# FFN up-projection: moving the Strassen weight-block sums from accumulating DMAs on the GpSimd queue to the Vector engine

A Trainium2 kernel in raw Bass, reviewed for correctness before it was run.

## The reference

~~~python
import math
import jax, jax.numpy as jnp
from jax import lax
import numpy as np
D_MODEL = 1024
BATCH = 1
SEQ = 128
DEPTH = 2
DEC_BATCH = 1
DEC_SEQ = 512
PAST_LEN = 128
GRID_W = 64
D_MIX = D_MODEL
D_ATTN = D_MIX // 2
D_CONV = D_MIX - D_ATTN
N_HEADS = 4
HEAD_DIM = D_ATTN // (2 * N_HEADS)
V_DIM = 2 * HEAD_DIM
CONV_W = 3
D_FF = 2816
ROPE_BASE = 10000.0
EPS = 1e-6
Q_BLOCK = 128
N_MOD = 6
D_IN = 3 * D_ATTN + 3 * D_CONV
SPLITS = (D_ATTN, 2 * D_ATTN, 3 * D_ATTN, 3 * D_ATTN + D_CONV, 3 * D_ATTN + 2 * D_CONV)
kernel_name = 'hybrid_diffattn_shortconv_dit_step'
def _rmsnorm(x, g):
    xf = x.astype(jnp.float32)
    r = lax.rsqrt(jnp.mean(xf * xf, axis=-1, keepdims=True) + EPS)
    return (xf * r).astype(x.dtype) * g
def _dwconv3(u, w):
    up = jnp.pad(u, ((0, 0), (1, 1), (0, 0)))
    return up[:, :-2] * w[0] + up[:, 1:-1] * w[1] + up[:, 2:] * w[2]
def _grid_angles(n_tok):
    rows = n_tok // GRID_W
    row = jnp.repeat(jnp.arange(rows, dtype=jnp.float32), GRID_W)
    col = jnp.tile(jnp.arange(GRID_W, dtype=jnp.float32), rows)
    n_freq = HEAD_DIM // 4
    inv = ROPE_BASE ** (-jnp.arange(n_freq, dtype=jnp.float32) / n_freq)
    return row[:, None] * inv[None], col[:, None] * inv[None]
def _rot_axis(x, ang):
    half = x.shape[-1] // 2
    cos = jnp.cos(ang)[None, :, None, None, :].astype(x.dtype)
    sin = jnp.sin(ang)[None, :, None, None, :].astype(x.dtype)
    x1, x2 = x[..., :half], x[..., half:]
    return jnp.concatenate([x1 * cos - x2 * sin, x2 * cos + x1 * sin], axis=-1)
def _rope_2d(x, ang_row, ang_col):
    h = HEAD_DIM // 2
    return jnp.concatenate([_rot_axis(x[..., :h], ang_row), _rot_axis(x[..., h:], ang_col)], axis=-1)
def _diff_attention(q, k, v, lam):
    bsz, lq = q.shape[:2]
    nb = lq // Q_BLOCK
    qb = q.reshape(bsz, nb, Q_BLOCK, N_HEADS, 2, HEAD_DIM).transpose(1, 0, 2, 3, 4, 5)
    scale = HEAD_DIM ** -0.5
    def block(qblk):
        s = jnp.einsum('bqhsd,bkhsd->bhsqk', qblk, k).astype(jnp.float32) * scale
        p = jax.nn.softmax(s, axis=-1)
        a = p[:, :, 0] - lam * p[:, :, 1]
        return jnp.einsum('bhqk,bkhe->bqhe', a.astype(v.dtype), v)
    o = lax.map(block, qb)
    return o.transpose(1, 0, 2, 3, 4).reshape(bsz, lq, N_HEADS, V_DIM)
def setup_inputs(seed: int = 0) -> dict:
    key = jax.random.key(seed)
    ks = jax.random.split(key, 24)
    f32 = jnp.float32
    nrm = lambda k, shape, s: jax.random.normal(k, shape, f32) * s
    return {
        'x_prompt': nrm(ks[0], (BATCH, SEQ, D_MODEL), 1.0),
        'x_sample': nrm(ks[1], (DEC_BATCH, DEC_SEQ, D_MODEL), 1.0),
        'cache_k': nrm(ks[2], (DEC_BATCH, DEPTH, PAST_LEN, N_HEADS, 2, HEAD_DIM), 1.0),
        'cache_v': nrm(ks[3], (DEC_BATCH, DEPTH, PAST_LEN, N_HEADS, V_DIM), 1.0),
        'c': nrm(ks[4], (DEC_BATCH, D_MODEL), 1.0),
        'c_ctx': nrm(ks[5], (D_MODEL,), 1.0),
        'w_mod': nrm(ks[6], (DEPTH, D_MODEL, N_MOD * D_MODEL), D_MODEL ** -0.5),
        'b_mod': nrm(ks[7], (DEPTH, N_MOD * D_MODEL), 0.02),
        'norm1_g': 1.0 + nrm(ks[8], (DEPTH, D_MODEL), 0.02),
        'w_in': nrm(ks[9], (DEPTH, D_MODEL, D_IN), D_MODEL ** -0.5),
        'q_norm_g': 1.0 + nrm(ks[10], (DEPTH, HEAD_DIM), 0.02),
        'k_norm_g': 1.0 + nrm(ks[11], (DEPTH, HEAD_DIM), 0.02),
        'lambda_q1': nrm(ks[12], (DEPTH, HEAD_DIM), 0.1),
        'lambda_k1': nrm(ks[13], (DEPTH, HEAD_DIM), 0.1),
        'lambda_q2': nrm(ks[14], (DEPTH, HEAD_DIM), 0.1),
        'lambda_k2': nrm(ks[15], (DEPTH, HEAD_DIM), 0.1),
        'subln_g': 1.0 + nrm(ks[16], (DEPTH, V_DIM), 0.02),
        'conv_w': nrm(ks[17], (DEPTH, CONV_W, D_CONV), CONV_W ** -0.5),
        'conv_norm_g': 1.0 + nrm(ks[18], (DEPTH, D_CONV), 0.02),
        'w_out': nrm(ks[19], (DEPTH, D_MIX, D_MODEL), D_MIX ** -0.5),
        'norm2_g': 1.0 + nrm(ks[20], (DEPTH, D_MODEL), 0.02),
        'w_up': nrm(ks[21], (DEPTH, D_MODEL, 2 * D_FF), D_MODEL ** -0.5),
        'ffn_conv_w': nrm(ks[22], (DEPTH, CONV_W, 2 * D_FF), CONV_W ** -0.5),
        'w_down': nrm(ks[23], (DEPTH, D_FF, D_MODEL), D_FF ** -0.5),
    }
def reference(x_prompt, x_sample, cache_k, cache_v, c, c_ctx, w_mod, b_mod, norm1_g, w_in,
              q_norm_g, k_norm_g, lambda_q1, lambda_k1, lambda_q2, lambda_k2, subln_g,
              conv_w, conv_norm_g, w_out, norm2_g, w_up, ffn_conv_w, w_down):
    def layer(l, x, cvec, ctx_kv, ang):
        m = (jax.nn.silu(cvec) @ w_mod[l] + b_mod[l])[..., None, :]
        sh1, sc1, g1, sh2, sc2, g2 = jnp.split(m, N_MOD, axis=-1)
        h = _rmsnorm(x, norm1_g[l]) * (1 + sc1) + sh1
        bsz, n = x.shape[:2]
        q, k, v, bg, cg, xc = jnp.split(h @ w_in[l], SPLITS, axis=-1)
        q = _rmsnorm(q.reshape(bsz, n, N_HEADS, 2, HEAD_DIM), q_norm_g[l])
        k = _rmsnorm(k.reshape(bsz, n, N_HEADS, 2, HEAD_DIM), k_norm_g[l])
        v = v.reshape(bsz, n, N_HEADS, V_DIM)
        if ang is None:
            k_all, v_all = k, v
        else:
            q = _rope_2d(q, *ang)
            k = _rope_2d(k, *ang)
            k_all = jnp.concatenate([ctx_kv[0], k], axis=1)
            v_all = jnp.concatenate([ctx_kv[1], v], axis=1)
        lam_init = 0.8 - 0.6 * math.exp(-0.3 * l)
        f = lambda a: a.astype(jnp.float32)
        lam = (jnp.exp(jnp.sum(f(lambda_q1[l]) * f(lambda_k1[l])))
               - jnp.exp(jnp.sum(f(lambda_q2[l]) * f(lambda_k2[l]))) + lam_init)
        o = _diff_attention(q, k_all, v_all, lam)
        o = (_rmsnorm(o, subln_g[l]) * (1.0 - lam_init)).reshape(bsz, n, D_ATTN)
        y = _rmsnorm(bg * _dwconv3(cg * xc, conv_w[l]), conv_norm_g[l])
        x = x + g1 * (jnp.concatenate([o, y], axis=-1) @ w_out[l])
        h2 = _rmsnorm(x, norm2_g[l]) * (1 + sc2) + sh2
        a, b = jnp.split(_dwconv3(h2 @ w_up[l], ffn_conv_w[l]), 2, axis=-1)
        x = x + g2 * ((jax.nn.silu(a) * b) @ w_down[l])
        return x, k, v
    xp = x_prompt
    ks_new, vs_new = [], []
    for l in range(DEPTH):
        xp, k_l, v_l = layer(l, xp, c_ctx, None, None)
        ks_new.append(k_l)
        vs_new.append(v_l)
    y_prompt = xp
    new_k = jnp.stack(ks_new, axis=1)
    new_v = jnp.stack(vs_new, axis=1)
    ang = _grid_angles(x_sample.shape[1])
    xs = x_sample
    for l in range(DEPTH):
        xs, _, _ = layer(l, xs, c, (cache_k[:, l], cache_v[:, l]), ang)
    y_sample = xs
    return (y_prompt, y_sample, new_k, new_v)
_drawn_inputs = setup_inputs
def setup_inputs(seed=0):
    import zlib
    import numpy as np
    out = dict(_drawn_inputs(seed))
    spreads = {}
    factors = {'norm1_g': 2.932,
     'q_norm_g': 8.0,
     'lambda_q1': 3.171,
     'lambda_q2': 4.166,
     'lambda_k2': 5.615,
     'subln_g': 6.35,
     'conv_norm_g': 5.401,
     'norm2_g': 3.163}
    for name, (base, spread) in spreads.items():
        noise = np.random.default_rng([zlib.crc32(name.encode()), seed]).standard_normal(out[name].shape)
        drawn = base * np.exp(spread * noise) if base else spread * noise
        out[name] = __import__('jax').numpy.asarray(drawn.astype(out[name].dtype))
    for name, factor in factors.items():
        out[name] = (out[name] * factor).astype(out[name].dtype)
    return out
~~~

## The kernel before

This version passed the check below.

Parts that the change does not touch are left out, as marked.

~~~python
import math
from contextlib import ExitStack
import concourse.bass as bass
import numpy as np
from concourse import mybir
F32 = mybir.dt.float32
F32R = mybir.dt.float32r
ALU = mybir.AluOpType
ACT = mybir.ActivationFunctionType
AX = mybir.AxisListType
ds = bass.ds
P = 128
D = 1024
KT = D // P
DEPTH = 2
SEQ, DEC, PAST = 128, 512, 128
NH, HD, VD = 4, 64, 128
D_ATTN = D_CONV = 512
FF = 2816
NMOD = 6
GRID_W = 64
EPS = 1e-6
SCALE = HD ** -0.5
T = 644
HALF = T // 2
C_PROMPT, C_SAMPLE = 1, 130
TOK_TILES = [C_PROMPT] + [C_SAMPLE + P * i for i in range(DEC // P)]
NT = len(TOK_TILES)
PIECES = [(C_PROMPT, SEQ, 0, C_PROMPT, 0), (C_SAMPLE, HALF - C_SAMPLE, 0, C_SAMPLE, 1),
          (HALF, C_SAMPLE + DEC - HALF, 1, 0, 1)]
TILE_CUTS = [(t, max(c0, h * HALF) - c0, min(c0 + P, (h + 1) * HALF) - max(c0, h * HALF), h, max(c0 - h * HALF, 0))
             for t, c0 in enumerate(TOK_TILES) for h in range(2) if max(c0, h * HALF) < min(c0 + P, (h + 1) * HALF)]
B_RMS = [(5, 6), (5, 6), (3, 4)]
B_SUM, C_SUM = 6, 400
N_KEY = PAST + DEC
TILE_SEQ = [0] + [1] * (DEC // P)
K_PROMPT, K_PAST, K_SAMPLE = 0, SEQ, SEQ + PAST
UC = 256
SLOT = KT * UC
QC, KH = 512, KT // 2
C_U, O_U, G_U = 6, 12, 16
N_SPLIT = 18
SPLIT_SLOT = N_SPLIT // 2
N_GATE, N_CLASSIC = FF // P, 2
CHUNKS = [6, 6, 5, 5]
CH0 = [0, 6, 12, 17]
S_LAYER = N_GATE - N_CLASSIC
BLK = KH * P
DW = 2 * P
MOD_PRE = 8
MOD_LAYER = 24
MOD_RING = MOD_LAYER - 2
RAW_SLOT = (N_SPLIT + MOD_RING) // 2
RAW_PRE = 0
MOD_PRE_G, MOD_LAYER_G = MOD_PRE // 2, MOD_LAYER // 2
NORM1, MIXN = NT * KT, 2 * 4
NORMED = NORM1 + MIXN
LAG = 3
QUAD = 32
LAST = DEPTH - 1
GAP_A = [10] * LAST + [6]
# ... lines 62 to 73 left out
ORDER = [load_order(l) for l in range(DEPTH)]
# ... lines 75 to 80 left out
BANKS = [(0, 1, 2), (3, 4, 5)]
B_GATE = [[(0, 1), (5, 6)], [(2, 3), (4, 7)]]
def chunk_of(g):
    return max(c for c in range(len(CHUNKS)) if CH0[c] <= g)
def s_gates(c):
    return range(max(CH0[c], N_CLASSIC), CH0[c] + CHUNKS[c])
def bank_set(g):
    step = sum(len(s_gates(c)) - 1 for c in range(chunk_of(g)))
    return (step + g - s_gates(chunk_of(g))[0]) % 2
def down_banks(c, m):
    last = bank_set(s_gates(c)[-1])
    other = BANKS[1 - last][0:2]
    return [other, (2, 5), BANKS[last][0:2]][m % 3]
def a22_block(g):
    return 7 - (g - s_gates(chunk_of(g))[0]) % 2
def su(l, g):
    return S_LAYER * l + g - N_CLASSIC
def loaded(l, g, b):
    if b >= 6:
        return 16 * (sum(a22_block(j) == b for j in range(N_CLASSIC, N_GATE)) * l
                     + sum(a22_block(j) == b for j in range(N_CLASSIC, g + 1)))
    return 16 * (su(l, g) + 1)
def summed(l, g):
    return 16 * (su(l, g) + 1)
def dm(l, c, m):
    return 8 * (len(CHUNKS) * l + c) + m
def dq(l, c, q):
    return 2 * (len(CHUNKS) * l + c) + q // 2
V_BMOD, V_N1, V_N2, V_CONV, V_CNG, V_SUB, V_FFN = 0, 48, 56, 64, 76, 80, 128
V_FT = 2 * FF // P
V_N = V_FFN + 3 * V_FT
ROUNDS = NH * NT
HALVES = 24
N_SMALL = 15
YT_BANKS = [6, 7, 0, 1, 3, 4, 2, 5, 6, 7]
YT_WAITS = {0: 4, 2: 6, 4: 7, NT: KT}
OT_BANKS = [2, 3, 4, 0, 1]
MOD_BANK = 7
PRE_BANKS = [7, 0, 1, 2]
# ... lines 120 to 123 left out
LAM_INIT = [0.8 - 0.6 * math.exp(-0.3 * i) for i in range(DEPTH)]
def hybrid_step(nc, x_prompt, x_sample, cache_k, cache_v, c_sample, c_ctx, w_mod, b_mod, norm1_g, w_in, q_norm_g,
# ... lines 126 to 128 left out
    with ctx:
        def sb(name, shape, dt=F32, scope=None):
            return (scope or ctx).enter_context(nc.sbuf_tensor(name, shape, dt))
        def sem(name):
            return ctx.enter_context(nc.semaphore(name))
# ... lines 134 to 214 left out
        ps = ctx.enter_context(nc.psum_tensor("ps", [P, 8, 512], F32))
# ... lines 216 to 247 left out
        nk_out = sem("nk_out")
        conv_full, cg_read, xb_read = sem("conv_full"), sem("cg_read"), sem("xb_read")
        qk_full, max_ready, exp_done, a_ready, aT_full, aT_ready, pv_full, o_read = (
            sem(s) for s in ("qk_full", "max_ready", "exp_done", "a_ready", "aT_full", "aT_ready", "pv_full",
                             "o_read"))
        orms_ready, on_ready, oT_full, oT_hi, oT_read, mix_ready = (
            sem(s) for s in ("orms_ready", "on_ready", "oT_full", "oT_hi", "oT_read", "mix_ready"))
        out_full = sem("out_full")
        xr_ready, hh2_ready, h2_ready, tsum_ready, thi_ready, t_ready = (
            sem(s) for s in ("xr_ready", "hh2_ready", "h2_ready", "tsum_ready", "thi_ready", "t_ready"))
        modx_full = sem("modx_full")
        blk_full = [sem("blk_full%d" % b) for b in range(8)]
        sum_full = {b: sem("sum_full%d" % b) for b in (1, 2, 4, 5)}
        up_hi = [sem("up_hi%d" % i) for i in range(4)]
        up_lo = [sem("up_lo%d" % i) for i in range(4)]
        dn_full, dn_hi, dn_lo = ([sem("%s%d" % (s, i)) for i in range(2)] for s in ("dn_full", "dn_hi", "dn_lo"))
        prod_done, gate_read = sem("prod_done"), sem("gate_read")
        s1_ready, p5_ready, u2_ready = sem("s1_ready"), sem("p5_ready"), sem("u2_ready")
        c11_ready, c12_ready, c21_ready, c22_ready = (sem(s) for s in ("c11_ready", "c12_ready", "c21_ready",
                                                                       "c22_ready"))
        cen_ready, taps_ready, silu_ready, gm_ready, gh_ready, g_ready = (
            sem(s) for s in ("cen_ready", "taps_ready", "silu_ready", "gm_ready", "gh_ready", "g_ready"))
        dn_done, dn_read = sem("dn_done"), sem("dn_read")
        yT_full, yT_read = sem("yT_full"), sem("yT_read")
        block = ctx.enter_context(nc.Block())
        def done(l, n):
            return 1 + l * SPLIT_SLOT + n // 2 + 1
# ... lines 275 to 284 left out
        w_mod_v = w_mod.rearrange("l (t p) n -> p (l t) n", p=P)
        @block.sync
        def _(sp):
            def load(b, src, t0, tiles, cols, width):
                hf = tiles // 2
                dst = raw[:, b, 0:tiles * width].rearrange("p (t n) -> p t n", n=width)
                for s in range(2):
                    sp.dma_start(dst[:, s * hf:(s + 1) * hf, :],
                                 src[:, ds(t0 + s * hf, hf), ds(cols, width)]).then_inc(raw_full[b], 16)
            def pre_load(u):
                dst = pre_unit(u).rearrange("p (t n) -> p t n", n=UC)
                for s in range(2):
                    sp.dma_start(dst[:, s * 4:(s + 1) * 4, :], w_mod_v[:, s * 4:(s + 1) * 4, u * UC:(u + 1) * UC]
# ... lines 298 to 308 left out
            for l in range(DEPTH):
# ... lines 310 to 333 left out
                if l:
                    sp.wait_ge(dn_lo[1], dq(l - 1, len(CHUNKS) - 1, 3) + 1)
                    split_unit(1)
                for r in range(2, len(ORDER[l])):
# ... lines 338 to 347 left out
                    if kind == "mod":
                        mod_unit(n, r % 2)
                    elif n < G_U:
                        split_unit(n)
                    else:
                        gate_unit(n % 2, n - G_U)
                def block(b, row, half, g):
                    sp.dma_start(raw_f[:, BLK * b:BLK * (b + 1)].rearrange("p (t n) -> p t n", n=P),
                                 w_up_v[:, l * KT + KH * half:l * KT + KH * (half + 1),
                                        row * FF + g * P:row * FF + (g + 1) * P]).then_inc(blk_full[b], 16)
                def up_blocks(g):
                    n, c = su(l, g), chunk_of(g)
                    i = g - s_gates(c)[0]
                    if i >= 2:
                        sp.wait_ge(up_lo[3], n - 1)
                    elif c == 0:
                        free_of_split(G_U + 1)
                    else:
                        sp.wait_ge(up_lo[3], su(l, CH0[c]))
                        if i:
                            sp.wait_ge(dn_lo[1], dq(l, c - 1, 3) + 1)
                    block(a22_block(g), 1, 1, g)
                    if i:
                        sp.wait_ge(up_lo[0], n)
                        sp.wait_ge(sum_full[2], summed(l, g - 1))
                        sp.wait_ge(sum_full[4], summed(l, g - 1))
                    elif c == 0:
                        free_of_split(G_U)
                        free_of_mod(2 * GAP_A[l] + 2)
                    else:
                        sp.wait_ge(dn_lo[0], dq(l, c - 1, 2) + 1)
                    block(0, 0, 0, g)
                    block(1, 1, 0, g)
                    if i:
                        sp.wait_ge(up_lo[1], n)
                        sp.wait_ge(sum_full[5], summed(l, g - 1))
                    block(2, 0, 0, g)
                    block(3, 0, 1, g)
                    if i:
                        sp.wait_ge(up_lo[2], n)
                    elif c:
                        sp.wait_ge(dn_lo[1], dq(l, c - 1, 3) + 1)
                    block(4, 1, 0, g)
                    block(5, 0, 1, g)
                def down_block(c, q):
                    last = s_gates(c)[-1]
                    if q == 0:
                        sp.wait_ge(up_lo[1], su(l, last) + 1)
                        for b in (2, 4, 5):
                            sp.wait_ge(sum_full[b], summed(l, last))
                    elif q == 1:
                        sp.wait_ge(up_lo[3], su(l, last) + 1)
                    else:
                        sp.wait_ge(dn_lo[q % 2], dq(l, c, q - 2) + 1)
                    k0 = l * (FF // P) + CH0[c]
                    sp.dma_start(raw[:, q % 2, 0:CHUNKS[c] * DW].rearrange("p (t n) -> p t n", n=DW),
                                 w_down_v[:, k0:k0 + CHUNKS[c], q * DW:(q + 1) * DW]).then_inc(dn_full[q % 2], 16)
                for c in range(len(CHUNKS)):
                    for g in s_gates(c):
                        up_blocks(g)
                    for q in range(4):
                        down_block(c, q)
                if l < LAST:
                    sp.wait_ge(dn_lo[0], dq(l, len(CHUNKS) - 1, 2) + 1)
                    load(0, w_in_v, (l + 1) * KT, KH, 0, QC)
            for j in range(2 * NT):
                kh, t = divmod(j, NT)
                sp.wait_ge(yT_read, j + 1)
                dst = y_prompt[0] if t == 0 else y_sample[0, (t - 1) * P:t * P, :]
                sp.dma_start(dst[:, kh * 512:(kh + 1) * 512], xin[:, t, kh * 512:(kh + 1) * 512]).then_inc(y_out, 16)
            sp.wait_ge(y_out, 16 * 2 * NT)
        @block.gpsimd
        def _(pool):
            ck = cache_k.rearrange("b l p h s d -> p (b l) (h s d)")
            cv = cache_v.rearrange("b l p h e -> p (b l) (h e)")
            nk = new_k.rearrange("b l p h s d -> p (b l) (h s d)")
            nv = new_v.rearrange("b l p h e -> p (b l) (h e)")
            for l in range(DEPTH):
                pool.wait_ge(stat_full, 3 * l + 1)
                pool.dma_start(kc[:, :], ck[:, ds(l, 1), :].rearrange("p a n -> p (a n)")).then_inc(kv_in, 16)
                pool.dma_start(v[:, 1, :], cv[:, ds(l, 1), :].rearrange("p a n -> p (a n)")).then_inc(kv_in, 16)
                pool.wait_ge(qk_ready, 2 * NT * l + NT + 1)
                pool.dma_start(nk[:, ds(l, 1), :].rearrange("p a n -> p (a n)"), qn[:, 0, :]).then_inc(nk_out, 16)
                pool.wait_ge(v_ready, NT * l + 1)
                pool.dma_start(nv[:, ds(l, 1), :].rearrange("p a n -> p (a n)"), v[:, 0, :]).then_inc(out_done, 16)
                def add_block(dst, src):
                    pool.dma_start(raw_f[:, BLK * dst:BLK * (dst + 1)], raw_f[:, BLK * src:BLK * (src + 1)],
                                   accum_op=ALU.add).then_inc(sum_full[dst], 16)
                for g in range(N_CLASSIC, N_GATE):
                    a22 = a22_block(g)
                    pool.wait_ge(blk_full[a22], loaded(l, g, a22))
                    pool.wait_ge(blk_full[1], loaded(l, g, 1))
                    add_block(1, a22)
                    pool.wait_ge(sum_full[1], summed(l, g))
                    pool.wait_ge(blk_full[2], loaded(l, g, 2))
                    add_block(2, 1)
                    pool.wait_ge(blk_full[0], loaded(l, g, 0))
                    pool.wait_ge(blk_full[4], loaded(l, g, 4))
                    add_block(4, 0)
                    pool.wait_ge(sum_full[2], summed(l, g))
                    pool.wait_ge(blk_full[5], loaded(l, g, 5))
                    add_block(5, 2)
            pool.wait_ge(out_done, 16 * DEPTH)
            pool.wait_ge(nk_out, 16 * DEPTH)
        def at(expr, i, by=1):
            return expr if i is None else expr + i * by
        @block.tensor
        def _(pe):
            mm = nc.tensor.matmul
            def gemm(out, b, kt, width, col, mov_hi, mov_lo):
                wh = w_hi[:, b, 0:kt * width].rearrange("p (t n) -> p t n", n=width)
                wl = w_lo[:, b, 0:kt * width].rearrange("p (t n) -> p t n", n=width)
                for k in range(kt):
                    mm(out, wh[:, k, col:col + P], mov_hi(k), start=k == 0, stop=False)
# ... lines 462 to 464 left out
            def mod_sum(l, h, u, b, landed_at):
                if b == "x":
                    pe.wait_ge(modx_full, 32 * (l + 1))
                    wu = mod_x[:, u, :].rearrange("p (t n) -> p t n", n=UC)
                elif l is None:
                    pe.wait_ge(pre_full[2 * h + u], 32)
                    wu = pre_unit(2 * h + u).rearrange("p (t n) -> p t n", n=UC)
# ... lines 472 to 553 left out
            for l in range(DEPTH):
# ... lines 555 to 792 left out
                def up_gate(g):
                    n, c = su(l, g), chunk_of(g)
                    i = g - s_gates(c)[0]
                    bx, by, bz = BANKS[bank_set(g)]
                    pe.wait_ge(up_lo[0], n + 1)
                    if i >= 2:
                        pe.wait_ge(c21_ready, n - 1)
                        pe.wait_ge(c12_ready, n - 1)
                    elif c == 0:
                        pe.wait_ge(gate_read, N_CLASSIC * l + i + 1)
                    else:
                        pe.wait_ge(dn_read, dm(l, c - 1, 7 if i else 5) - 8 * l + 1)
# ... lines 805 to 808 left out
                    pe.wait_ge(s1_ready, n + 1)
                    pe.wait_ge(up_lo[1], n + 1)
                    if g == N_CLASSIC:
                        pe.wait_ge(t_ready, 4 * l + 2)
                    product(2, T2, bx, False)
                    if g == N_CLASSIC:
                        pe.wait_ge(gate_read, N_CLASSIC * l + 2)
                    elif i == 0:
                        pe.wait_ge(dn_read, dm(l, c - 1, 7) - 8 * l + 1)
                    product(3, B21, bz, True)
                    pe.wait_ge(u2_ready, n + 1)
                    pe.wait_ge(up_lo[2], n + 1)
                    if g == N_CLASSIC:
                        pe.wait_ge(t_ready, 4 * l + 3)
# ... lines 823 to 825 left out
                    pe.wait_ge(c22_ready, n + 1)
                    pe.wait_ge(up_lo[3], n + 1)
                    if g == N_CLASSIC:
                        pe.wait_ge(t_ready, 4 * l + 4)
# ... lines 830 to 843 left out
                def down_chunk(c):
                    kf, n = CHUNKS[c], su(l, s_gates(c)[-1])
                    pe.wait_ge(dn_lo[0], dq(l, c, 0) + 1)
                    pe.wait_ge(g_ready, N_GATE * l + CH0[c] + kf - 1)
                    pe.wait_ge(c21_ready, n)
                    pe.wait_ge(c12_ready, n)
                    down(c, 0, 0, kf - 1)
                    pe.wait_ge(c11_ready, n + 1)
                    down(c, 1, 0, kf - 1)
                    pe.wait_ge(g_ready, N_GATE * l + CH0[c] + kf)
                    down(c, 0, kf - 1, kf)
                    down(c, 1, kf - 1, kf)
                    for m in range(2, KT):
                        if m % 2 == 0:
                            pe.wait_ge(dn_lo[m // 2 % 2], dq(l, c, m // 2) + 1)
                        if m == 2:
                            pe.wait_ge(c21_ready, n + 1)
# ... lines 861 to 881 left out
        def _(act):
            A = nc.scalar.activation
# ... lines 884 to 905 left out
            for dst, src in small:
                act.dma_start(dst, src).then_inc(small_in, 16)
            for l in range(DEPTH):
                fr = ffn_conv_w[l].rearrange("w (t n) -> (w t) n", n=P)
# ... lines 910 to 936 left out
            for l in range(DEPTH):
# ... lines 938 to 955 left out
                def qk_copy(n):
# ... lines 957 to 965 left out
                    act.wait_ge(qkT_full, 11 * l + (n + 1))
                    A(dst, ps[:, bank, :].rearrange("p (s n) -> p s n", n=P), ACT.Copy).then_inc(qkT_read, 1)
                def item(p, t):
                    if t < NT - 1:
# ... lines 970 to 1088 left out
                def gate_copy(g):
                    act.wait_ge(unit_done[g], done(l, G_U + g))
                    if g:
                        act.wait_ge(taps_ready, 2 * (N_GATE * l + g))
                    for s in range(2):
                        b0, b1 = B_GATE[g][s]
# ... lines 1095 to 1101 left out
                def c21(g):
                    n = su(l, g)
                    act.wait_ge(prod_done, 7 * n + 7)
                    act.wait_ge(taps_ready, 2 * (N_GATE * l + g))
                    A(ub[:, 1, 0:HALF], ps[:, BANKS[bank_set(g)][0], 0:HALF], ACT.Copy, scale=-1.0
                      ).then_inc(c21_ready, 1)
                def centre(g, s):
                    if g < N_CLASSIC:
                        act.wait_ge(gate_read, N_CLASSIC * l + g + 1)
                    else:
                        act.wait_ge(c12_ready, su(l, g) + 1)
                        if s:
                            act.wait_ge(c21_ready, su(l, g) + 1)
                    act.wait_ge(gm_ready, N_GATE * l + g)
                    w = V_FFN + V_FT + s * (V_FT // 2) + g
                    A(cen[:, s, :], ub[:, s, :], ACT.Copy, scale=vecs[:, l, w:w + 1]).then_inc(cen_ready, 1)
                def silu(g):
                    act.wait_ge(taps_ready, 2 * (N_GATE * l + g) + 1)
                    A(cen[:, 0, :], cen[:, 0, :], ACT.Silu).then_inc(silu_ready, 1)
                def gate_hi(g):
                    c = chunk_of(g)
                    act.wait_ge(gm_ready, N_GATE * l + g + 1)
                    if dm(l, c, 0):
                        act.wait_ge(dn_done, dm(l, c, 0))
                    if g == N_CLASSIC:
                        act.wait_ge(t_ready, 4 * l + 4)
                    A(gg[:, g - CH0[c], 0, :], gt[:, :], ACT.Copy).then_inc(gh_ready, 1)
                def up_split_hi(g, i):
                    n, c = su(l, g), chunk_of(g)
                    if g == N_CLASSIC:
                        act.wait_ge(unit_done[i // 2], done(l, G_U + i // 2))
                    elif g == CH0[c]:
                        act.wait_ge(dn_done, dm(l, c - 1, 5 + 2 * (i // 2)) + 1)
                    else:
                        act.wait_ge(prod_done, 7 * (n - 1) + (2, 4, 6, 7)[i])
                    if i == 3:
                        b = a22_block(g)
                        act.wait_ge(blk_full[b], loaded(l, g, b))
                        A(whi_f[:, 6 * BLK:7 * BLK], raw_f[:, b * BLK:(b + 1) * BLK], ACT.Copy).then_inc(up_hi[3], 1)
                        return
                    if i == 0:
                        act.wait_ge(blk_full[0], loaded(l, g, 0))
                        act.wait_ge(sum_full[1], summed(l, g))
                    elif i == 1:
                        act.wait_ge(sum_full[2], summed(l, g))
                        act.wait_ge(blk_full[3], loaded(l, g, 3))
                    else:
                        act.wait_ge(sum_full[4], summed(l, g))
                        act.wait_ge(sum_full[5], summed(l, g))
                    A(whi_f[:, 2 * i * BLK:2 * (i + 1) * BLK], raw_f[:, 2 * i * BLK:2 * (i + 1) * BLK], ACT.Copy
                      ).then_inc(up_hi[i], 1)
                def down_split_hi(c, q):
                    n = su(l, s_gates(c)[-1])
                    if q < 2:
                        act.wait_ge(prod_done, 7 * n + (3, 7)[q])
                    else:
                        act.wait_ge(dn_done, dm(l, c, 2 * q - 3) + 1)
                    act.wait_ge(dn_full[q % 2], 16 * (dq(l, c, q) + 1))
                    w = CHUNKS[c] * DW
                    A(w_hi[:, q % 2, 0:w], raw[:, q % 2, 0:w], ACT.Copy).then_inc(dn_hi[q % 2], 1)
                def snapshot(g, dst, bank, product, read, ready):
                    n = su(l, g)
                    act.wait_ge(prod_done, 7 * n + product)
                    act.wait_ge(read, n)
                    A(dst[:, :], ps[:, bank, 0:HALF], ACT.Copy).then_inc(ready, 1)
                gate_copy(0)
                combo_hi(T1, 0, 0, 1)
                centre(0, 0)
                combo_hi(T2, 1, 1, 3)
                centre(0, 1)
                up_split_hi(N_CLASSIC, 0)
                combo_hi(T3, 0, 1, 2)
                silu(0)
                up_split_hi(N_CLASSIC, 1)
                gate_hi(0)
                for c in range(len(CHUNKS)):
                    for g in s_gates(c):
                        bx, by, bz = BANKS[bank_set(g)]
                        prev = g - 1 if g > CH0[c] else None
                        nxt = g + 1 if g + 1 < CH0[c] + CHUNKS[c] else None
                        if g == s_gates(c)[0]:
                            up_split_hi(g, 2)
                        if prev is not None:
                            if prev < N_CLASSIC:
                                gate_copy(prev)
                            else:
# ... lines 1188 to 1239 left out
        def _(dve):
            V = nc.vector
# ... lines 1242 to 1285 left out
            def x_squares(ks):
                for k in ks:
                    dve.wait_ge(sq_ready, k + 1)
                    dve.drain()
                    V.tensor_tensor(ssq[:, :], ssq[:, :], tmp[:, k % 2, :], ALU.add).then_inc(
                        ssq_ready if k == KT - 2 else sq_added, 1)
            x_copies(range(0, KT))
# ... lines 1293 to 1318 left out
            def reciprocals_of(l, which):
                dve.wait_ge(stat_full, 3 * l + (1 + which))
                V.tensor_reduce(rms5[:, :], ps[:, B_SUM, C_SUM:C_SUM + 2 * NT].rearrange(
                    "p (a t) -> p t a", a=2), axis=AX.X, op=ALU.add).then_inc(sum_ready, 1)
                dve.wait_ge(rms_ready, 3 * l + (1 + which))
                V.reciprocal(rms5[:, :], rms5[:, :])
# ... lines 1325 to 1338 left out
            for l in range(DEPTH):
# ... lines 1340 to 1400 left out
                for p in range(3):
# ... lines 1402 to 1404 left out
                    for t in range(NT if p < 2 else 0):
# ... lines 1406 to 1435 left out
                        dve.drain()
                        V.tensor_tensor(qn[:, t, :], rt[:, 0, :], rt[:, 1, :], ALU.add).then_inc(qk_ready, 1)
                    if p == 2:
                        split_lo(7)
                mod_post(l, 5)
                for i in range(HALVES):
                    unit, tile, h = i // 4, (i % 4) // 2, i % 2
                    pair, kind = divmod(unit, 3)
                    if 1 <= i < ROUNDS + 1:
# ... lines 1445 to 1452 left out
                        V.scalar_tensor_tensor(out=probs[:, r, 0, 0:w], in0=probs[:, r, 1, 0:w],
                                               scalar=rec[:, r, 1:2], in1=probs[:, r, 0, 0:w], op0=ALU.mult,
                                               op1=ALU.add).then_inc(a_ready, 1)
                    if i == ROUNDS + 2:
                        dve.wait_ge(orms_ready, l + 1)
# ... lines 1458 to 1540 left out
                def add_to_x(banks, vec, k, i, signal):
# ... lines 1542 to 1548 left out
                    ins.then_inc(signal, 1)
                def add_square(k, i, last):
                    dve.wait_ge(sq_ready, at(16 * l + (KT + k + 1), i, 2))
                    ins = V.tensor_tensor(ssq[:, :], ssq[:, :], sq[:, :], ALU.add)
# ... lines 1553 to 1597 left out
                h11, h12, h21, h22 = (hfv[:, KH * i:KH * (i + 1), h, :] for i in range(2) for h in range(2))
                def combo_lo(part, src, order):
                    dve.wait_ge(thi_ready, 4 * l + order)
                    V.tensor_tensor(hc_lo[:, :, part, :], src, hc_hi[:, :, part, :].bitcast(F32), ALU.subtract
                                    ).then_inc(t_ready, 1)
                def taps(g, s, j):
                    w = V_FFN + j * V_FT + s * (V_FT // 2) + g
                    return V.scalar_tensor_tensor(out=cen[:, s, 1:T - 1], in0=ub[:, s, j:j + T - 2],
                                                  scalar=vecs[:, l, w:w + 1], in1=cen[:, s, 1:T - 1], op0=ALU.mult,
                                                  op1=ALU.add)
                def centred(g, s):
                    dve.wait_ge(cen_ready, 2 * (N_GATE * l + g) + s + 1)
                def gate_mult(g):
                    dve.wait_ge(silu_ready, N_GATE * l + g + 1)
                    dve.wait_ge(taps_ready, 2 * (N_GATE * l + g) + 2)
                    dve.wait_ge(gh_ready, N_GATE * l + g)
                    V.tensor_tensor(gt[:, :], cen[:, 0, :], cen[:, 1, :], ALU.mult).then_inc(gm_ready, 1)
                def gate_lo(g):
                    c = chunk_of(g)
                    dve.wait_ge(gh_ready, N_GATE * l + g + 1)
                    V.tensor_tensor(gg[:, g - CH0[c], 1, :], gt[:, :], gg[:, g - CH0[c], 0, :].bitcast(F32),
                                    ALU.subtract).then_inc(g_ready, 1)
                def up_split_lo(g, i):
                    dve.wait_ge(up_hi[i], su(l, g) + 1)
                    c0, c1 = (2 * i * BLK, 2 * (i + 1) * BLK) if i < 3 else (6 * BLK, 7 * BLK)
                    r0 = c0 if i < 3 else a22_block(g) * BLK
                    V.tensor_tensor(wlo_f[:, c0:c1], raw_f[:, r0:r0 + c1 - c0], whi_f[:, c0:c1].bitcast(F32),
                                    ALU.subtract).then_inc(up_lo[i], 1)
                def down_split_lo(c, q):
                    dve.wait_ge(dn_hi[q % 2], dq(l, c, q) + 1)
                    w = CHUNKS[c] * DW
                    V.tensor_tensor(w_lo[:, q % 2, 0:w], raw[:, q % 2, 0:w], w_hi[:, q % 2, 0:w].bitcast(F32),
                                    ALU.subtract).then_inc(dn_lo[q % 2], 1)
                def c11(g):
                    n = su(l, g)
                    dve.wait_ge(prod_done, 7 * n + 4)
                    dve.wait_ge(s1_ready, n + 1)
                    V.tensor_tensor(ub[:, 0, 0:HALF], ps[:, BANKS[bank_set(g)][2], 0:HALF], s1[:, :], ALU.add
                                    ).then_inc(c11_ready, 1)
                def c22(g):
                    n = su(l, g)
                    dve.wait_ge(prod_done, 7 * n + 5)
                    dve.wait_ge(p5_ready, n + 1)
                    V.scalar_tensor_tensor(out=ub[:, 1, HALF:T], in0=ps[:, BANKS[bank_set(g)][0], 0:HALF],
                                           scalar=-1.0, in1=p5[:, :], op0=ALU.mult, op1=ALU.subtract
                                           ).then_inc(c22_ready, 1)
                def c12(g):
                    n = su(l, g)
                    dve.wait_ge(prod_done, 7 * n + 6)
                    dve.wait_ge(u2_ready, n + 1)
                    V.tensor_tensor(ub[:, 0, HALF:T], ps[:, BANKS[bank_set(g)][1], 0:HALF], u2[:, :], ALU.add
                                    ).then_inc(c12_ready, 1)
                def down_add(c, m):
# ... lines 1651 to 1658 left out
                dve.drain()
                V.scalar_tensor_tensor(out=h21, in0=h22, scalar=-1.0, in1=h21, op0=ALU.mult, op1=ALU.subtract
                                       ).then_inc(tsum_ready, 1)
                combo_lo(T2, h22, 2)
                centred(0, 0)
                taps(0, 0, 0)
                centred(0, 1)
                taps(0, 1, 0)
                combo_lo(T3, h12, 3)
                dve.drain()
                taps(0, 0, 2).then_inc(taps_ready, 1)
                taps(0, 1, 2).then_inc(taps_ready, 1)
                up_split_lo(N_CLASSIC, 0)
                gate_mult(0)
                up_split_lo(N_CLASSIC, 1)
                gate_lo(0)
                for c in range(len(CHUNKS)):
                    for g in s_gates(c):
                        prev = g - 1 if g > CH0[c] else None
                        nxt = g + 1 if g + 1 < CH0[c] + CHUNKS[c] else None
                        if prev is None:
                            down_add(c - 1, 6)
                        if g == s_gates(c)[0]:
                            up_split_lo(g, 2)
                        if prev is None:
                            down_add(c - 1, 7)
                            up_split_lo(g, 3)
                            up_split_lo(nxt, 0)
                        else:
                            centred(prev, 0)
                            taps(prev, 0, 0)
                            up_split_lo(g, 3)
                            dve.drain()
                            taps(prev, 0, 2).then_inc(taps_ready, 1)
                            if g == N_CLASSIC:
                                combo_lo(T4, h21, 4)
                            centred(prev, 1)
                            taps(prev, 1, 0)
                            if nxt is not None:
                                up_split_lo(nxt, 0)
                            dve.drain()
                            taps(prev, 1, 2).then_inc(taps_ready, 1)
                            gate_mult(prev)
                        c11(g)
                        if nxt is not None:
                            up_split_lo(nxt, 1)
                        else:
                            down_split_lo(c, 0)
                        c22(g)
                        if prev is not None:
                            gate_lo(prev)
                        c12(g)
                        if nxt is not None:
                            up_split_lo(nxt, 2)
                    last = CH0[c] + CHUNKS[c] - 1
                    centred(last, 0)
                    taps(last, 0, 0)
                    centred(last, 1)
                    taps(last, 1, 0)
                    dve.drain()
                    taps(last, 0, 2).then_inc(taps_ready, 1)
                    taps(last, 1, 2).then_inc(taps_ready, 1)
                    gate_mult(last)
                    gate_lo(last)
                    down_split_lo(c, 1)
                    final = c == len(CHUNKS) - 1
# ... lines 1725 to 1730 left out
                    down_split_lo(c, 2)
                    square_sum(0)
                    down_add(c, 1)
                    square_sum(1)
                    down_add(c, 2)
                    down_split_lo(c, 3)
                    square_sum(2)
                    down_add(c, 3)
                    square_sum(3)
                    down_add(c, 4)
                    square_sum(4)
                    if not final:
                        up_split_lo(CH0[c + 1], 0)
                    down_add(c, 5)
                    square_sum(5)
                    if not final:
                        up_split_lo(CH0[c + 1], 1)
                        continue
                    if l < LAST:
                        split_lo_of(l + 1, 0)
                    down_add(c, 6)
                    square_sum(6)
                    down_add(c, 7)
def _tables():
    half = HD // 2
# ... lines 1756 to 1758 left out
    ang = np.concatenate([np.tile(pos.astype(np.float32)[:, None] * inv[None], (1, 2))
                          for pos in (tok // GRID_W, tok % GRID_W)], axis=1)
    sign = np.tile(np.repeat(np.float32([-1, 1]), nf), 2)
# ... lines 1762 to 1765 left out
_INS = ['x_prompt', 'x_sample', 'cache_k', 'cache_v', 'c', 'c_ctx', 'w_mod', 'b_mod', 'norm1_g', 'w_in', 'q_norm_g',
        'k_norm_g', 'lambda_q1', 'lambda_k1', 'lambda_q2', 'lambda_k2', 'subln_g', 'conv_w', 'conv_norm_g', 'w_out',
        'norm2_g', 'w_up', 'ffn_conv_w', 'w_down']
_OUTS = [(1, SEQ, D), (1, DEC, D), (1, DEPTH, SEQ, NH, 2, HD), (1, DEPTH, SEQ, NH, VD)]
def kernel(**inputs):
# ... lines 1771 to 1775 left out
    for name in _INS + ["ident", "rope"]:
        a = np.ascontiguousarray(inputs[name] if name in inputs else tables[name])
        arrays[f"in_{name}_dram"] = a
        args.append(nc.dram_tensor(f"in_{name}_dram", a.shape, mybir.dt.from_np(a.dtype), kind="ExternalInput").ap())
    for i, shape in enumerate(_OUTS):
        args.append(nc.dram_tensor(f"out_{i}_dram", shape, F32, kind="ExternalOutput").ap())
# ... lines 1782 to 1785 left out
~~~

## The change

The Strassen-style up-projection needs four sums of weight blocks per gate. They were built by loading extra copies of A11, A21 and A12 and running four accumulating DMAs per gate from the GpSimd queue. The new version loads only the four distinct blocks (0, 1, 3 and the A22 block) and has the Vector engine form the sums in `block_sums`, just before the low-part splits that use them. This removes three block loads and four accumulating DMAs per gate. It also replaces the four `sum_full` semaphores with one counter, `add_ready`, raised four times per gate.

~~~diff
--- before.py
+++ after.py
@@ -98,10 +98,8 @@
 def loaded(l, g, b):
     if b >= 6:
         return 16 * (sum(a22_block(j) == b for j in range(N_CLASSIC, N_GATE)) * l
                      + sum(a22_block(j) == b for j in range(N_CLASSIC, g + 1)))
-    return 16 * (su(l, g) + 1)
-def summed(l, g):
     return 16 * (su(l, g) + 1)
 def dm(l, c, m):
     return 8 * (len(CHUNKS) * l + c) + m
 def dq(l, c, q):
@@ -256,9 +254,9 @@
         xr_ready, hh2_ready, h2_ready, tsum_ready, thi_ready, t_ready = (
             sem(s) for s in ("xr_ready", "hh2_ready", "h2_ready", "tsum_ready", "thi_ready", "t_ready"))
         modx_full = sem("modx_full")
         blk_full = [sem("blk_full%d" % b) for b in range(8)]
-        sum_full = {b: sem("sum_full%d" % b) for b in (1, 2, 4, 5)}
+        add_ready = sem("add_ready")
         up_hi = [sem("up_hi%d" % i) for i in range(4)]
         up_lo = [sem("up_lo%d" % i) for i in range(4)]
         dn_full, dn_hi, dn_lo = ([sem("%s%d" % (s, i)) for i in range(2)] for s in ("dn_full", "dn_hi", "dn_lo"))
         prod_done, gate_read = sem("prod_done"), sem("gate_read")
@@ -368,10 +366,8 @@
                             sp.wait_ge(dn_lo[1], dq(l, c - 1, 3) + 1)
                     block(a22_block(g), 1, 1, g)
                     if i:
                         sp.wait_ge(up_lo[0], n)
-                        sp.wait_ge(sum_full[2], summed(l, g - 1))
-                        sp.wait_ge(sum_full[4], summed(l, g - 1))
                     elif c == 0:
                         free_of_split(G_U)
                         free_of_mod(2 * GAP_A[l] + 2)
                     else:
@@ -379,23 +375,13 @@
                     block(0, 0, 0, g)
                     block(1, 1, 0, g)
                     if i:
                         sp.wait_ge(up_lo[1], n)
-                        sp.wait_ge(sum_full[5], summed(l, g - 1))
-                    block(2, 0, 0, g)
                     block(3, 0, 1, g)
-                    if i:
-                        sp.wait_ge(up_lo[2], n)
-                    elif c:
-                        sp.wait_ge(dn_lo[1], dq(l, c - 1, 3) + 1)
-                    block(4, 1, 0, g)
-                    block(5, 0, 1, g)
                 def down_block(c, q):
                     last = s_gates(c)[-1]
                     if q == 0:
                         sp.wait_ge(up_lo[1], su(l, last) + 1)
-                        for b in (2, 4, 5):
-                            sp.wait_ge(sum_full[b], summed(l, last))
                     elif q == 1:
                         sp.wait_ge(up_lo[3], su(l, last) + 1)
                     else:
                         sp.wait_ge(dn_lo[q % 2], dq(l, c, q - 2) + 1)
@@ -429,25 +415,8 @@
                 pool.wait_ge(qk_ready, 2 * NT * l + NT + 1)
                 pool.dma_start(nk[:, ds(l, 1), :].rearrange("p a n -> p (a n)"), qn[:, 0, :]).then_inc(nk_out, 16)
                 pool.wait_ge(v_ready, NT * l + 1)
                 pool.dma_start(nv[:, ds(l, 1), :].rearrange("p a n -> p (a n)"), v[:, 0, :]).then_inc(out_done, 16)
-                def add_block(dst, src):
-                    pool.dma_start(raw_f[:, BLK * dst:BLK * (dst + 1)], raw_f[:, BLK * src:BLK * (src + 1)],
-                                   accum_op=ALU.add).then_inc(sum_full[dst], 16)
-                for g in range(N_CLASSIC, N_GATE):
-                    a22 = a22_block(g)
-                    pool.wait_ge(blk_full[a22], loaded(l, g, a22))
-                    pool.wait_ge(blk_full[1], loaded(l, g, 1))
-                    add_block(1, a22)
-                    pool.wait_ge(sum_full[1], summed(l, g))
-                    pool.wait_ge(blk_full[2], loaded(l, g, 2))
-                    add_block(2, 1)
-                    pool.wait_ge(blk_full[0], loaded(l, g, 0))
-                    pool.wait_ge(blk_full[4], loaded(l, g, 4))
-                    add_block(4, 0)
-                    pool.wait_ge(sum_full[2], summed(l, g))
-                    pool.wait_ge(blk_full[5], loaded(l, g, 5))
-                    add_block(5, 2)
             pool.wait_ge(out_done, 16 * DEPTH)
             pool.wait_ge(nk_out, 16 * DEPTH)
         def at(expr, i, by=1):
             return expr if i is None else expr + i * by
@@ -1139,16 +1108,14 @@
                         act.wait_ge(blk_full[b], loaded(l, g, b))
                         A(whi_f[:, 6 * BLK:7 * BLK], raw_f[:, b * BLK:(b + 1) * BLK], ACT.Copy).then_inc(up_hi[3], 1)
                         return
                     if i == 0:
-                        act.wait_ge(blk_full[0], loaded(l, g, 0))
-                        act.wait_ge(sum_full[1], summed(l, g))
+                        act.wait_ge(add_ready, 4 * n + 2)
                     elif i == 1:
-                        act.wait_ge(sum_full[2], summed(l, g))
+                        act.wait_ge(add_ready, 4 * n + 3)
                         act.wait_ge(blk_full[3], loaded(l, g, 3))
                     else:
-                        act.wait_ge(sum_full[4], summed(l, g))
-                        act.wait_ge(sum_full[5], summed(l, g))
+                        act.wait_ge(add_ready, 4 * n + 4)
                     A(whi_f[:, 2 * i * BLK:2 * (i + 1) * BLK], raw_f[:, 2 * i * BLK:2 * (i + 1) * BLK], ACT.Copy
                       ).then_inc(up_hi[i], 1)
                 def down_split_hi(c, q):
                     n = su(l, s_gates(c)[-1])
@@ -1627,8 +1594,22 @@
                     dve.wait_ge(dn_hi[q % 2], dq(l, c, q) + 1)
                     w = CHUNKS[c] * DW
                     V.tensor_tensor(w_lo[:, q % 2, 0:w], raw[:, q % 2, 0:w], w_hi[:, q % 2, 0:w].bitcast(F32),
                                     ALU.subtract).then_inc(dn_lo[q % 2], 1)
+                def block_sums(g):
+                    a22 = a22_block(g)
+                    rb = [raw_f[:, b * BLK:(b + 1) * BLK] for b in range(8)]
+                    dve.wait_ge(blk_full[0], loaded(l, g, 0))
+                    dve.wait_ge(blk_full[1], loaded(l, g, 1))
+                    V.tensor_tensor(rb[4], rb[0], rb[1], ALU.add).then_inc(add_ready, 1)
+                    dve.wait_ge(blk_full[a22], loaded(l, g, a22))
+                    dve.drain()
+                    V.tensor_tensor(rb[1], rb[1], rb[a22], ALU.add).then_inc(add_ready, 1)
+                    dve.wait_ge(add_ready, 4 * su(l, g) + 2)
+                    V.tensor_tensor(rb[2], rb[0], rb[1], ALU.add).then_inc(add_ready, 1)
+                    dve.wait_ge(blk_full[3], loaded(l, g, 3))
+                    dve.wait_ge(add_ready, 4 * su(l, g) + 3)
+                    V.tensor_tensor(rb[5], rb[3], rb[2], ALU.add).then_inc(add_ready, 1)
                 def c11(g):
                     n = su(l, g)
                     dve.wait_ge(prod_done, 7 * n + 4)
                     dve.wait_ge(s1_ready, n + 1)
@@ -1667,8 +1648,9 @@
                 combo_lo(T3, h12, 3)
                 dve.drain()
                 taps(0, 0, 2).then_inc(taps_ready, 1)
                 taps(0, 1, 2).then_inc(taps_ready, 1)
+                block_sums(N_CLASSIC)
                 up_split_lo(N_CLASSIC, 0)
                 gate_mult(0)
                 up_split_lo(N_CLASSIC, 1)
                 gate_lo(0)
@@ -1682,8 +1664,9 @@
                             up_split_lo(g, 2)
                         if prev is None:
                             down_add(c - 1, 7)
                             up_split_lo(g, 3)
+                            block_sums(nxt)
                             up_split_lo(nxt, 0)
                         else:
                             centred(prev, 0)
                             taps(prev, 0, 0)
@@ -1694,8 +1677,9 @@
                                 combo_lo(T4, h21, 4)
                             centred(prev, 1)
                             taps(prev, 1, 0)
                             if nxt is not None:
+                                block_sums(nxt)
                                 up_split_lo(nxt, 0)
                             dve.drain()
                             taps(prev, 1, 2).then_inc(taps_ready, 1)
                             gate_mult(prev)
@@ -1739,8 +1723,9 @@
                     square_sum(3)
                     down_add(c, 4)
                     square_sum(4)
                     if not final:
+                        block_sums(CH0[c + 1])
                         up_split_lo(CH0[c + 1], 0)
                     down_add(c, 5)
                     square_sum(5)
                     if not final:
~~~

## The check

The check is the build for the chip, then a run in the instruction-level simulator with its race detector on. The run must end, and the outputs must be finite and agree with the reference within bounds. The ways it can end:

A. it passes
B. a data race: two accesses to the same memory (SBUF, PSUM or DRAM) that nothing orders, a PSUM bank conflict among them
C. a semaphore race: a wait that different increments can meet, or an increment or clear that is not ordered with a wait and can change what the wait sees
D. deadlock or hang: instructions wait on each other for ever, whether the build finds the cycle, the simulator stops, or the run times out
E. NaN or inf turns up in an output or on the way
F. wrong values: finite, but they differ from the reference by more than the check allows
G. a read of memory that was never written or still holds another tile's data, or an access out of bounds
H. the build refuses the kernel: no space, an operand or instruction that the hardware rules do not allow, or a check of the builder such as low-precision accumulation
I. the chip stops the program with an error

## The review, before the run

**Arithmetic.** The old results were block 1 = A21+A22, block 2 = A11+A21+A22, block 4 = A11+A21 and block 5 = A12+block 2. The new code forms `rb[4]` from `rb[0]` and `rb[1]` before `rb[1]` is overwritten, then `rb[1]`, `rb[2]`, and `rb[5]` from `rb[3]`, which holds A12. The sums are the same.

**Counts on `add_ready`.** Gate 2 is summed before the loop. The `nxt` calls cover the later gates of each chunk, and `block_sums(CH0[c + 1])` covers the first gate of the next. That is 20 gates per layer in order, matching `S_LAYER`. Only DVE increments the counter, so `4 * n + 2`, `+ 3` and `+ 4` each name one add. Safe.

**Order inside `block_sums`.** `dve.drain()` stands between the read of `rb[1]` and its in-place write. The waits at `+ 2` and `+ 3` cover the reads of `rb[1]` and `rb[2]`. Safe.

**Reuse of raw blocks.** ACT's reads of blocks 2, 4 and 5 for gate g finish before DVE's `up_split_lo(g, 1)` and `(g, 2)`, through `up_hi`. Both precede `block_sums(nxt)`. A down slot covers at most 1536 columns, so blocks 0–2 and 4–6, and `down_split_lo(c, 3)` precedes `block_sums(CH0[c + 1])`. SP's reload of 0 and 1 waits for `up_lo[0]`, and of 3 for `up_lo[1]`; both come after the sums in DVE order. At the first gate, SP issues block 0 only after the free-of-split and free-of-mod waits. The DVE writes to 2, 4 and 5 inherit that order through `blk_full[0]`. Safe.

**SP progress.** Within the loop, the `up_lo[0]`, `up_lo[1]` and `up_lo[3]` waits for gate g+1's blocks are met by DVE work placed before `block_sums(g+1)`. No cycle there.

**ACT against DVE at the start of each layer's gates.** This is the place to trust least. The sums used to come from the GpSimd queue, independent of DVE's position. Now ACT's `up_split_hi(g, 0)` waits for DVE to reach `block_sums(g)`. ACT's order is unchanged:

- `combo_hi(T1, 0, 0, 1)`, `centre(0, 0)`, `combo_hi(T2, 1, 1, 3)`, `centre(0, 1)`
- `up_split_hi(N_CLASSIC, 0)`
- `combo_hi(T3, 0, 1, 2)`

DVE's order is:

- `combo_lo(T2, h22, 2)`, four lines of `centred` and `taps`
- `combo_lo(T3, h12, 3)`
- a drain and two `taps`, then `block_sums(N_CLASSIC)`

Layer 0, with n = `su(0, 2)` = 0: ACT reaches `up_split_hi(2, 0)` and stops at `act.wait_ge(add_ready, 4 * n + 2)`, needing 2. DVE passes T2, since `thi_ready` is 2, and passes both `centred` waits. It then stops in `combo_lo(T3, h12, 3)` at `dve.wait_ge(thi_ready, 4 * l + order)`, needing 3.

The third high part is `combo_hi(T3, ...)`, behind ACT's blocked wait. `add_ready` is still 0 because `block_sums(2)` is behind DVE's blocked wait. ACT waits for DVE and DVE for ACT.

The body of `combo_hi` is not shown, but `combo_lo` subtracts `hc_hi[:, :, part, :]`. The T3 low part therefore truly needs T3's high part, whatever the exact counter. No other engine can raise `add_ready`. PE and SP then stall behind `up_lo[0]`, which needs 1 for gate 2's product and for gate 3's blocks 0 and 1.

Putting `block_sums(N_CLASSIC)` before `combo_lo(T3, ...)`, or ACT's split after `combo_hi(T3, ...)`, would break this cycle. The steady-state ACT loop is partly hidden, and its `up_split_hi(nxt, 0)` needs the same check against what DVE waits for before `block_sums(nxt)`.

**Other classes.** Operands are fp32 in SBUF with whole-block slices, and no new memory is allocated. The first new cross-engine wait is already the one that cannot be met, so a race or wrong value is unlikely to appear earlier.

A 3%, B 3%, C 1%, D 90%, E 0.5%, F 1%, G 0.5%, H 1%, I 0%.

Forecast: D.

## The result

The version deadlocked.

~~~text
DeadlockException: Deadlock detected!
simulate(): machine quiescent with 10 timeline(s) still parked — deadlock:
  core 0 I-12231: parked on SemWait { wait: SyncWait { sync_type: semaphore, id: 192, ant_name: Some("add_ready"), wait_mode: sem_ge_imm, wait_value: Some(2), wait_reg: None }, receive_overhead_ns: 8 }
  core 0 I-12233: parked on DeviceAcquire { device: Engine { engine: Activation, component: WAIT_STAGE }, role: OTHER, parts: DeviceParts { mask: 65535, mode: 0 } }
  core 0 I-12235: parked on DeviceAcquire { device: Engine { engine: Activation, component: WAIT_STAGE }, role: OTHER, parts: DeviceParts { mask: 65535, mode: 0 } }
  core 0 I-12238: parked on DeviceAcquire { device: Engine { engine: Activation, component: WAIT_STAGE }, role: OTHER, parts: DeviceParts { mask: 65535, mode: 0 } }
  core 0 I-15356: parked on SemWait { wait: SyncWait { sync_type: semaphore, id: 181, ant_name: Some("thi_ready"), wait_mode: sem_ge_imm, wait_value: Some(3), wait_reg: None }, receive_overhead_ns: 7 }
  core 0 I-15357: parked on DeviceAcquire { device: Engine { engine: DVE, component: WAIT_STAGE }, role: OTHER, parts: DeviceParts { mask: 65535, mode: 0 } }
  core 0 I-18265: parked on DeviceAcquire { device: Engine { engine: Activation, component: WAIT_STAGE }, role: OTHER, parts: DeviceParts { mask: 65535, mode: 0 } }
  core 0 I-201: parked on SemWait { wait: SyncWait { sync_type: semaphore, id: 197, ant_name: Some("up_lo0"), wait_mode: sem_ge_imm, wait_value: Some(1), wait_reg: None }, receive_overhead_ns: 0 }
  core 0 I-3257: parked on SemWait { wait: SyncWait { sync_type: semaphore, id: 197, ant_name: Some("up_lo0"), wait_mode: sem_ge_imm, wait_value: Some(1), wait_reg: None }, receive_overhead_ns: 12 }
  core 0 I-665: parked on SemWait { wait: SyncWait { sync_type: semaphore, id: 141, ant_name: Some("stat_full"), wait_mode: sem_ge_imm, wait_value: Some(4), wait_reg: None }, receive_overhead_ns: 8 }
  Core 0: ACT waits for DVE, DVE waits for ACT.
  Core 0: ACT is stuck at I-12231 (Activation, kernel.py:1118): add_ready (Sem192) is 0 and must be >= 2. DVE I-15362 (TensorTensor, kernel.py:1603) would add 1, but comes 5 instructions after I-15356, where DVE is stuck; 159 more instructions would add to it.
  Core 0: DVE is stuck at I-15356 (TensorTensor, kernel.py:1568): thi_ready (Sem181) is 2 and must be >= 3. ACT I-12233 (Activation, kernel.py:1057) would add 1, but comes 1 instruction after I-12231, where ACT is stuck; 5 more instructions would add to it.
[cut]
~~~

## The repair

A later version passed the same check. Against the failing version:

~~~diff
--- before.py
+++ after.py
@@ -1592,18 +1592,19 @@
                                     ALU.subtract).then_inc(up_lo[i], 1)
                 def down_split_lo(c, q):
                     dve.wait_ge(dn_hi[q % 2], dq(l, c, q) + 1)
                     w = CHUNKS[c] * DW
                     V.tensor_tensor(w_lo[:, q % 2, 0:w], raw[:, q % 2, 0:w], w_hi[:, q % 2, 0:w].bitcast(F32),
                                     ALU.subtract).then_inc(dn_lo[q % 2], 1)
                 def block_sums(g):
                     a22 = a22_block(g)
                     rb = [raw_f[:, b * BLK:(b + 1) * BLK] for b in range(8)]
+                    dve.drain()
                     dve.wait_ge(blk_full[0], loaded(l, g, 0))
                     dve.wait_ge(blk_full[1], loaded(l, g, 1))
                     V.tensor_tensor(rb[4], rb[0], rb[1], ALU.add).then_inc(add_ready, 1)
                     dve.wait_ge(blk_full[a22], loaded(l, g, a22))
                     dve.drain()
                     V.tensor_tensor(rb[1], rb[1], rb[a22], ALU.add).then_inc(add_ready, 1)
                     dve.wait_ge(add_ready, 4 * su(l, g) + 2)
                     V.tensor_tensor(rb[2], rb[0], rb[1], ALU.add).then_inc(add_ready, 1)
                     dve.wait_ge(blk_full[3], loaded(l, g, 3))
@@ -1639,23 +1640,23 @@
                 combo_lo(T1, h11, 1)
                 dve.drain()
                 V.scalar_tensor_tensor(out=h21, in0=h22, scalar=-1.0, in1=h21, op0=ALU.mult, op1=ALU.subtract
                                        ).then_inc(tsum_ready, 1)
                 combo_lo(T2, h22, 2)
                 centred(0, 0)
                 taps(0, 0, 0)
                 centred(0, 1)
                 taps(0, 1, 0)
+                block_sums(N_CLASSIC)
                 combo_lo(T3, h12, 3)
                 dve.drain()
                 taps(0, 0, 2).then_inc(taps_ready, 1)
                 taps(0, 1, 2).then_inc(taps_ready, 1)
-                block_sums(N_CLASSIC)
                 up_split_lo(N_CLASSIC, 0)
                 gate_mult(0)
                 up_split_lo(N_CLASSIC, 1)
                 gate_lo(0)
                 for c in range(len(CHUNKS)):
                     for g in s_gates(c):
                         prev = g - 1 if g > CH0[c] else None
                         nxt = g + 1 if g + 1 < CH0[c] + CHUNKS[c] else None
                         if prev is None:
~~~

## Which parts matter

Each of these was run through the same check:

- only the part of the repair at lines 1601 to 1601 (from `dve.wait_ge(blk_full[0], loaded(l, g, 0))`) of the failing version: deadlocked, as before
- only the part of the repair at lines 1648 to 1648 (from `combo_lo(T3, h12, 3)`) of the failing version: failed with a data race ("RaceCondition: Single-core race (core 0) / READ(raw) without proper synchronization with prior op WRITE(raw) which is DVE instruction #537, but this READ is only synchronized with DVE instructions through #536. / Prior Instruction I-15376 : DVE TensorTensor out=[dt.float32@raw_set+512:[[4096, 128], [1, 512]]] in=[dt.float32@raw_set+512:[[4096, 128], [1, 512]], dt.float32@raw_set+3584:[[4096, 128], [1, 512]]] op=AluOpType.add  update:S[add_ready]++1")
- only the part of the repair at lines 1652 to 1652 (from `block_sums(N_CLASSIC)`) of the failing version: deadlocked, as before
- the repair without its part at lines 1601 to 1601 (from `dve.wait_ge(blk_full[0], loaded(l, g, 0))`) of the failing version: failed with a data race ("RaceCondition: Single-core race (core 0) / WRITE(raw) without proper synchronization with prior op READ(raw) which is DVE instruction #621, but this WRITE is only synchronized with DVE instructions through #617. / Prior Instruction I-15568 : DVE TensorTensor wait:S[dn_hi1]>=2 out=[dt.float32r@w_lo_set+2048:[[4096, 128], [1, 1536]]] in=[dt.float32@raw_set+2048:[[4096, 128], [1, 1536]], dt.float32@w_hi_set+2048:[[4096, 128], [1, 1536]]] op=AluOpType.subtract  update:S[dn_lo1]++1")
- the repair without its part at lines 1648 to 1648 (from `combo_lo(T3, h12, 3)`) of the failing version: deadlocked, as before
- the repair without its part at lines 1652 to 1652 (from `block_sums(N_CLASSIC)`) of the failing version: failed with a data race ("RaceCondition: Single-core race (core 0) / READ(raw) without proper synchronization with prior op WRITE(raw) which is DVE instruction #537, but this READ is only synchronized with DVE instructions through #536. / Prior Instruction I-15378 : DVE TensorTensor out=[dt.float32@raw_set+512:[[4096, 128], [1, 512]]] in=[dt.float32@raw_set+512:[[4096, 128], [1, 512]], dt.float32@raw_set+3584:[[4096, 128], [1, 512]]] op=AluOpType.add  update:S[add_ready]++1")

## Why

**The lines.** The change makes ACT's first high split of a gate wait for DVE: `act.wait_ge(add_ready, 4 * n + 2)`. It places `block_sums(N_CLASSIC)`, the only code that can raise `add_ready` that early, after `combo_lo(T3, h12, 3)` and the drain and two `taps` that follow it. ACT's order was left as it was.

- **ACT, code order:** `up_split_hi(N_CLASSIC, 0)`, then `combo_hi(T3, 0, 1, 2)`.
- **DVE, code order:** `combo_lo(T3, h12, 3)`, then `block_sums(N_CLASSIC)`.

**The arithmetic.** For layer 0, `su(0, 2)` is 0, so ACT needs `add_ready` at 2. It stops at I-12231 (kernel.py:1118) with the value 0.

ACT has issued the T1 and T2 high parts, so `thi_ready` is 2. DVE's `combo_lo` for order 3 waits at `4 * l + order` = 3 and stops at I-15356.

The next increment of `thi_ready` is ACT's I-12233, behind ACT's wait. The next increment of `add_ready` is DVE's I-15362, behind DVE's wait. Neither can move.

The other parked waits follow:

- Two wait for `up_lo0` at 1. That fits PE's `pe.wait_ge(up_lo[0], n + 1)` at gate 2 and SP's `sp.wait_ge(up_lo[0], n)` at gate 3.
- One waits for `stat_full` at 4. That fits Pool's wait for layer 1.

The old version had no such edge, because the GpSimd queue formed gate 2's sums without needing DVE to pass `combo_lo(T3, h12, 3)`.

**What cures it.** Moving `block_sums(N_CLASSIC)` above `combo_lo(T3, h12, 3)` removes the cycle. In the lines shown before that point, DVE waits on ACT for the T1 and T2 high parts and the two `centre` results, all of which ACT issues before `up_split_hi(N_CLASSIC, 0)`. At gate 2, SP loads blocks 0, 1 and 3 without an `up_lo` wait. The move is two parts, an insertion and a deletion:

- The deletion alone, or the repair without the insertion, deadlocks as before.
- The insertion without the deletion ends in a race on `raw_set+512`. By the code, the first call has already raised `add_ready` to 4, so the second call's wait for 2 no longer orders its read of `rb[1]` behind its own in-place add. That report is an artefact of calling it twice.

**What the added drain does.** It has no part in the deadlock: alone, it deadlocks as before. It cures a second fault of the same change, hidden behind the first.

Without it, the repair ends in a race. The prior read waits for `dn_hi1` at 2. Since `dq(l, c, q) + 1` = 2 with odd q gives l = 0, c = 0, q = 3, that read is `down_split_lo(0, 3)`. It covers columns 2048 to 3583 of `raw`, which are blocks 4, 5 and 6 (`BLK` is 512).

The writer is not printed. The first DVE write into that range afterwards, in the lines shown, is `rb[4]` in `block_sums(CH0[1])`, and a drain at the head of `block_sums` clears the report. The drain adds real ordering, so it is more than a silencer.

Both pieces are needed for the pass.

**Not settled.** Whether other calls of `block_sums` would also race without the drain is not shown. Reordering ACT instead (T3's high part before the split) was not run.

## On a chip

Yes: the two waits depend on each other in program order, and the Trainium skill's "PSUM — Partial Sum Buffer" says the ScalarE and VectorE queues are strict FIFO, so both engines would stop for good. Its "Debugging Trainium Hangs" lists unsatisfiable semaphore waits as a cause of hangs and describes the execute timeout that follows; no chip run is shown. For the second fault, the write-after-read race, nothing shown says whether a chip would give wrong data.

## The review in hindsight

The forecast and the cause were right. The deciding step was to write out ACT's and DVE's orders side by side and put values in: ACT needing `add_ready` at 2 and DVE needing `thi_ready` at 3, each increment behind the other's wait. The report shows those values, and the stall at `up_lo[0]` needing 1 as well.

There is one real flaw, in "Reuse of raw blocks". It says "`down_split_lo(c, 3)` precedes `block_sums(CH0[c + 1])`" and closes the item with "Safe." That takes program order on DVE as ordering enough. The repair without its drain failed with a race whose prior read is that split; the writer is not printed, but the code points to `rb[4]` in that call.

The code gave the hint. Inside `block_sums` the author of the lines drains before the in-place write of `rb[1]`, which overwrites what the add just before reads, and the review itself relied on that drain. The same question applied to the first write, `rb[4]`, with no drain at the head of the function and only waits on block loads there.

So the review's proposed reordering, "Putting `block_sums(N_CLASSIC)` before `combo_lo(T3, ...)`", does break the cycle as it says, but would not have passed the check by itself.

## What to carry to other kernels

When work moves from an independent queue onto an engine that already runs a long in-order program, list the new waits it creates. Then compare the two engines' code orders around each one: every increment must stand before any wait on the same engine that needs the other side to get past the new wait.

Also recheck buffer reuse for the moved writes. A write that takes over a buffer from a DMA now follows same-engine reads, and this race detector does not accept program order alone between them. A deadlock can hide such a race, so one cured failure does not clear the rest of the change.
